# A change to a kernel

A Trainium2 kernel in raw Bass. Each change is traced through the code before it is run; then its result is given, and at the end why.

## The inputs

From the reference program:

~~~python
D_MODEL = 1024
BATCH = 1
SEQ = 256
DEPTH = 2
DEC_BATCH = 8
DEC_SEQ = 1
PAST_LEN = 2048
PAGE_SIZE = 128
N_EVEN = (DEPTH + 1) // 2
N_ODD = DEPTH // 2
SSD_HEAD_DIM = 64
SSD_HEADS = 16
D_SSD = SSD_HEADS * SSD_HEAD_DIM
SSD_GROUPS = 4
SSD_HEADS_PER_GROUP = SSD_HEADS // SSD_GROUPS
SSD_STATE = 128
SSD_CONV = 4
SSD_CHUNK = 128
SSD_CONV_DIM = D_SSD + 2 * SSD_GROUPS * SSD_STATE
DT_MIN = 0.001
DT_MAX = 0.1
GMLP_CHUNK = 128
GMLP_GROUPS = 8
D_GMLP = D_MODEL
GMLP_GROUP_DIM = D_GMLP // GMLP_GROUPS
IN_DIM = D_SSD + SSD_CONV_DIM + SSD_HEADS + 2 * D_GMLP
MIX_DIM = D_SSD + D_GMLP
D_CONF = D_MODEL
CONF_KERNEL = 31
D_FF = 2816
N_EXPERTS = 8
TOP_K = 2
RMS_EPS = 1e-6
LN_EPS = 1e-5
kernel_name = "hybrid_ssd_gmlp_conformer_moe_step"
~~~

The reference program's inputs, by name, type and shape:

~~~text
x_prompt: float32 [1, 256, 1024]
x_sample: float32 [8, 1, 1024]
state_ssm: float32 [1, 8, 16, 64, 128]
state_ssd_conv: float32 [1, 8, 3, 2048]
state_conf_conv: float32 [1, 8, 30, 1024]
norm_mix_even: float32 [1, 1024]
w_in_even: float32 [1, 1024, 5136]
ssd_conv_w: float32 [1, 4, 2048]
ssd_conv_b: float32 [1, 2048]
ssd_dt_bias: float32 [1, 16]
ssd_a_log: float32 [1, 16]
ssd_d: float32 [1, 16]
ssd_norm: float32 [1, 1024]
gmlp_ln_g: float32 [1, 1024]
gmlp_ln_b: float32 [1, 1024]
gmlp_w_s: float32 [1, 8, 128, 128]
gmlp_b_s: float32 [1, 8, 128]
w_out_even: float32 [1, 2048, 1024]
norm_ffn_even: float32 [1, 1024]
ffn_w_gate: float32 [1, 1024, 2816]
ffn_w_up: float32 [1, 1024, 2816]
ffn_w_down: float32 [1, 2816, 1024]
norm_mix_odd: float32 [1, 1024]
conf_w1: float32 [1, 1024, 2048]
conf_b1: float32 [1, 2048]
conf_dw_w: float32 [1, 31, 1024]
conf_dw_b: float32 [1, 1024]
conf_ln_g: float32 [1, 1024]
conf_ln_b: float32 [1, 1024]
conf_w2: float32 [1, 1024, 1024]
conf_b2: float32 [1, 1024]
norm_ffn_odd: float32 [1, 1024]
moe_router: float32 [1, 1024, 8]
moe_w_gate: float32 [1, 8, 1024, 2816]
moe_w_up: float32 [1, 8, 1024, 2816]
moe_w_down: float32 [1, 8, 2816, 1024]
final_norm: float32 [1024]
~~~

## The kernel

This version passes the check below. Parts that the changes do not touch are left out, as marked.

~~~python
from contextlib import ExitStack
import concourse.bass as bass
from concourse import mybir
F32 = mybir.dt.float32
I32 = mybir.dt.int32
ALU = mybir.AluOpType
ACT = mybir.ActivationFunctionType
AX = mybir.AxisListType
P = 128
D = 1024
DC = D // P
TP = 256
TS = 8
T = TP + TS
BLK = 3
ROWS = (P, P, TS)
XBC = 16
HEADS = 16
HD = 64
# ... lines 20 to 23 left out
EXP = 8
SEQ_RANK = (0, 4, 1, 5, 2, 3, 6, 7)
SEQ_CAP = (128, 64, 96, 64, 96, 96, 64, 64)
REPS = {64: 1, 96: 2, 128: 2}
STATIC = 7
XROUNDS = 4
PIECES = 24
# ... lines 31 to 36 stand in the diff
KC = 31
POOL_CHUNKS = ()
# ... lines 39 to 43 left out
ITEMS = 1 + EXP * XROUNDS
# ... lines 45 to 57 left out
def psum_tiles():
    out = []
    def add(name, *drained):
        out.append((name, drained))
# ... lines 62 to 119 left out
    for c in range(DC):
        add(("fd", c), ("res_ready", 8 + c + 1))
# ... lines 122 to 125 left out
        add(("taps", c), ("cc_taps", n + 1))
    for i in range(2):
# ... lines 128 to 139 stand in the diff
    out = []
    for s in range(EXP + 1):
        cap = SEQ_CAP[min(s, EXP - 1)]
        def use(*banks):
            got = tuple(at[b - 4] if b in banks else None for b in (4, 5))
            for b in banks:
                at[b - 4] += 1
# ... lines 147 to 161 left out
USES = bank_uses()
# ... lines 163 to 167 left out
def build(nc, i, o):
    TILES = psum_tiles()
    NUM = {name: n for n, (name, _) in enumerate(TILES)}
    RING = 7
    ctx = ExitStack()
    with ctx:
# ... lines 174 to 176 left out
        def sem(name):
            if name not in sems:
                sems[name] = ctx.enter_context(nc.semaphore(name))
            return sems[name]
        for _, drained in TILES:
# ... lines 182 to 186 left out
        XT = XTt[:, :].rearrange("p (c t) -> p c t", c=DC)
        H = Ht[:, :].rearrange("p (c t) -> p c t", c=DC)
        ident = sb("ident", P)
        ones = sb("ones", P)
# ... lines 191 to 195 left out
        par = sb("par", 512)
        iota = sb("iota", P)
        iota64 = sb("iota64", P)
        rstd = sb("rstd", T)
        muS = sb("muS", T)
        eps = sb("eps", 2)
# ... lines 202 to 204 left out
        def reg(at, n):
            return region[:, at:at + n]
# ... lines 207 to 258 left out
        SQ2 = reg(5808, DC * T).rearrange("p (c t) -> p c t", c=DC)
# ... lines 260 to 271 left out
        htok = reg(0, 3072).rearrange("p (k d) -> p k d", k=BLK)
# ... lines 273 to 278 left out
        acc = reg(8704, 3072).rearrange("p (k d) -> p k d", k=BLK)
        ysb = reg(11776, 1024)
        xg = reg(12800, 1024).rearrange("p (c j) -> p c j", c=DC)
        Sel = reg(13824, BLK * P).rearrange("p (k j) -> p k j", k=BLK)
        SelG = reg(14208, BLK * P).rearrange("p (k j) -> p k j", k=BLK)
        SelGT = reg(14592, BLK * P)
        sgm = reg(14976, 2 * QCH).rearrange("p (s j) -> p s j", s=2)
        rt = reg(15680, 1408)
        L = rt[:, 0:24]
        rank = rt[:, 24:48]
        m1 = rt[:, 48:72]
        m2 = rt[:, 72:96]
        mask = rt[:, 96:120]
# ... lines 292 to 312 stand in the diff
        over = rt[:, 1012:1020]
        pm = rt[:, 1020:1044]
        gm = rt[:, 1044:1068]
        perm = rt[:, 1072:1136]
        pt1 = rt[:, 1136:1328]
        fgain = reg(17088, 1024)
        SelX = Ht[:, 0:BLK * P].rearrange("p (k j) -> p k j", k=BLK)
        SelXT = Ht[:, BLK * P:2 * BLK * P]
        iota32 = reg(20416, P)
# ... lines 322 to 324 left out
        def tile(name):
            return psum[NUM[name] % RING]
        def filled(eng, name):
            eng.wait_ge(sem("psum_full"), NUM[name] + 1)
# ... lines 329 to 341 left out
        STEP = {}
# ... lines 343 to 358 left out
        wrt = sb("wrt", DC * EXP)
        bc = lambda ap, axis, shape: ap.unsqueeze(axis).broadcast_to(shape)
        block = ctx.enter_context(nc.Block())
        @block.sync
        def _(sp):
# ... lines 364 to 435 left out
            def expert(e, seq, begun=True):
# ... lines 437 to 439 left out
                def load_up(n, k):
                    for j in range(2):
                        for m, w in ((0, g), (1, u)):
                            at = n + 2 * j + m
                            slot = at % 8
                            if begun or at >= 8:
                                sp.wait_ge(sem("w_used"), seq * PIECES + (at - 7))
# ... lines 447 to 479 left out
        def _(pool):
            g = nc.gpsimd
            order = [0]
            def then(ins):
                order[0] += 1
                ins.then_inc(sem("pool_step"), 1)
                pool.wait_ge(sem("pool_step"), order[0])
            then(g.memset(ident[:, :], 0.0))
            g.affine_select(out=ident[:, :], in_=ident[:, :], compare_op=ALU.not_equal, fill=1.0, base=0,
                            pattern=[[-1, P]], channel_multiplier=1).then_inc(sem("ident_ready"), 1)
            g.memset(ones[:, :], 1.0).then_inc(sem("ones_ready"), 1)
            then(g.memset(esel, 0.0))
            g.affine_select(out=esel.rearrange("h c (s m) -> h c s m", s=2),
                            in_=esel.rearrange("h c (s m) -> h c s m", s=2), compare_op=ALU.not_equal, fill=1.0,
                            base=0, pattern=[[-2, DC], [-1, 2], [0, HD]],
                            channel_multiplier=1).then_inc(sem("esel_ready"), 1)
            then(g.memset(bsel, 0.0))
            g.affine_select(out=bsel, in_=bsel, compare_op=ALU.not_equal, fill=1.0, base=0,
                            pattern=[[-1, TS], [0, P]], channel_multiplier=1).then_inc(sem("const_ready"), 1)
            then(g.memset(upper[:, :], 1.0))
            g.affine_select(out=upper[:, :], in_=upper[:, :], compare_op=ALU.is_ge, fill=0.0, base=0,
                            pattern=[[1, P]], channel_multiplier=-1).then_inc(sem("const_ready"), 1)
            then(g.memset(supper[:, :], 1.0))
            g.affine_select(out=supper[:, :], in_=supper[:, :], compare_op=ALU.is_gt, fill=0.0, base=0,
                            pattern=[[1, P]], channel_multiplier=-1).then_inc(sem("const_ready"), 1)
            then(g.memset(negm[:, :], 0.0))
            g.affine_select(out=negm[:, :], in_=negm[:, :], compare_op=ALU.is_ge, fill=NEG_BIG, base=0,
                            pattern=[[1, P]], channel_multiplier=-1).then_inc(sem("const_ready"), 1)
            g.iota(iota[:, :], pattern=[[1, P]], base=0, channel_multiplier=0,
                   allow_small_or_imprecise_dtypes=True).then_inc(sem("const_ready"), 1)
            g.iota(iota64[:, :], pattern=[[0, 2], [1, P // 2]], base=0, channel_multiplier=0,
                   allow_small_or_imprecise_dtypes=True).then_inc(sem("const_ready"), 1)
            pool.wait_ge(sem("ws_loaded"), 16)
            g.affine_select(out=wsn, in_=wsn, compare_op=ALU.is_ge, fill=0.0, base=0,
                            pattern=[[0, DC], [-1, P]], channel_multiplier=1).then_inc(sem("wsn_ready"), 1)
# ... lines 515 to 523 left out
            def decay(b):
                pool.wait_ge(sem(f"st_loaded{b % 4}"), 16 * (b // 4 + 1))
                s = st[:, b % 4]
                g.tensor_tensor(s, s, bc(drv[:, :, 8 + b], 2, [P, DC, NST]), ALU.mult).then_inc(sem("st_decayed"), 1)
            decay(0)
            decay(1)
            for b in range(TS):
# ... lines 531 to 534 left out
                    pool.wait_ge(sem("sy_mul"), b)
                    load_state(b + 3)
# ... lines 537 to 542 stand in the diff
                last = g.tensor_tensor(ctmp[:, 240 * c:240 * (c + 1)].rearrange("p (b k) -> p b k", b=TS), ccbv[:, c],
                                       bc(wt[:, c, :], 1, [P, TS, 30]), ALU.mult)
            last.then_inc(sem("ctmp_ready"), 1)
            for n, c in enumerate(POOL_CHUNKS):
                pool.wait_ge(sem("ca_ready"), c + 1)
                dst = CC[:, c, 0:TP]
                w = [par[:, COL["conf_dw_w"] + 8 * k + c:COL["conf_dw_w"] + 8 * k + c + 1] for k in range(KC)]
                b = COL["conf_dw_b"] + c
                then(g.tensor_scalar(dst, ca[:, c, 0:TP], w[0], par[:, b:b + 1], ALU.mult, ALU.add))
                for k in range(1, KC):
                    then(g.tensor_scalar(ptmp[:, k % 2], ca[:, c, k:k + TP], w[k], 1.0, ALU.mult, ALU.mult))
                    ins = g.tensor_tensor(dst, dst, ptmp[:, k % 2], ALU.add)
                    if k < KC - 1:
# ... lines 556 to 575 stand in the diff
                pool.wait_ge(sem(f"st_stored{b}"), 32)
            pool.wait_ge(sem("crow_stored"), 32)
# ... lines 578 to 583 left out
        def _(act):
# ... lines 585 to 588 left out
            act.dma_start(xtk[0:TS, 2, :], i["x_sample"].rearrange("b s d -> (b s) d")).then_inc(sem("x_loaded"), 16)
            def square(k, c, SQ):
                if k == 0:
                    act.wait_ge(sem("xT_ready"), 6)
# ... lines 593 to 605 stand in the diff
                filled(act, ("wsT", k))
                a.activation(wsT[:, 512 * k:512 * (k + 1)], tile(("wsT", k))[:, :], ACT.Copy).then_inc(
# ... lines 608 to 625 left out
            a.activation(dtm, dtm, ACT.Ln, bias=ones[:, 0:1]).then_inc(sem("dt_act"), 1)
# ... lines 627 to 636 left out
            a.activation(dtx[0:TS, 16:32], adt[0:TS, 32:48], ACT.Exp).then_inc(sem("sda_ready"), 1)
# ... lines 638 to 645 left out
            for c in range(DC):
# ... lines 647 to 650 left out
                if c == 3:
                    for k in range(2):
                        filled(act, ("sBC", k))
                        a.activation(sBC[:, 512 * k:512 * (k + 1)], tile(("sBC", k))[0:TS, :], ACT.Copy).then_inc(
# ... lines 655 to 657 left out
            for k in range(DC):
                filled(act, ("u", k))
# ... lines 660 to 665 stand in the diff
            root("lnv_var", 1)
            act.wait_ge(sem("tot_ready"), 2)
# ... lines 668 to 672 left out
            for k in range(2):
                filled(act, ("vrow", k))
                a.activation(vrows[:, 512 * k:512 * (k + 1)], tile(("vrow", k))[0:TS, :], ACT.Copy).then_inc(
# ... lines 676 to 700 left out
                a.activation(fsto[:, 512 * k:512 * (k + 1)], tile(("fst", k))[:, :], ACT.Copy).then_inc(
                    sem("fst_ready"), 1)
# ... lines 703 to 708 stand in the diff
            for g in range(GR):
                filled(act, ("gn", g))
                if g >= 2:
                    act.wait_ge(sem("yn_ready"), 2 * g - 2)
                a.activation((rstd, muS)[g % 2][:, :], tile(("gn", g))[:, 0:T], ACT.Sqrt, scale=1.0 / 256,
                             bias=eps[:, 0:1]).then_inc(sem("gn_read"), 1)
            for c in range(DC):
                square(1, c, SQ2)
# ... lines 717 to 726 left out
            for k in range(4):
# ... lines 728 to 733 stand in the diff
            def diagonal(n):
# ... lines 735 to 738 left out
                a.activation(diag[:, n % DIAGS, :], ident[:, :], ACT.Copy, scale=par[:, w:w + 1]).then_inc(
                    sem("diag_ready"), 1)
            for c in range(DC):
# ... lines 742 to 745 left out
                a.activation(sgb[:, c % 2, :], tile(("cg", c))[:, 0:T], ACT.Sigmoid,
                             bias=par[:, bcol:bcol + 1]).then_inc(sem("sg_ready"), 1)
                for n in range(8 * c, min(8 * c + 8, DIAGS)):
                    diagonal(n)
            for n, c in enumerate(PE_CHUNKS):
# ... lines 751 to 754 left out
                a.activation(CC[:, c, 0:TP], tile(("taps", c))[:, 0:TP], ACT.Identity, bias=par[:, b:b + 1]).then_inc(
# ... lines 756 to 759 left out
                    sem("crw_ready"), 1)
# ... lines 761 to 766 stand in the diff
            root("lnc_var", 1)
            for c in range(DC):
                act.wait_ge(sem("cc_norm"), c + 1)
# ... lines 770 to 783 stand in the diff
                    act.wait_ge(sem("moe_zero"), 1)
# ... lines 785 to 790 stand in the diff
                act.wait_ge(sem("t_full4"), n4 + 1)
                a.activation(xg[:, 0:4, 0:cap], psum[4][:, 0:4 * cap].rearrange("p (c j) -> p c j", c=4),
                             ACT.Copy).then_inc(sem("t_free4"), 1)
            def moe_item(s, t):
                cap = SEQ_CAP[s]
# ... lines 796 to 847 left out
            moe_xg(SEQ_CAP[0], 0)
            for s in range(STATIC):
                moe_item(s, 0)
            act.wait_ge(sem("rounds_ready"), 1)
# ... lines 852 to 857 stand in the diff
                act.wait_ge(sem("t_free5"), items * STEP5 + (USES[EXP]["start"][1] - STEP5 + k + 1))
                a.activation(fsq[0:n, :], acc[0:n, k, :], ACT.Square, accum_out=ssum[0:n, k:k + 1]).then_inc(
                    sem("fin_sq"), 1)
                act.wait_ge(sem("fin_sq"), k + 1)
                a.activation(ssum[0:n, k:k + 1], ssum[0:n, k:k + 1], ACT.Sqrt, scale=1.0 / D,
                             bias=eps[0:n, 0:1]).then_inc(sem("fin_root"), 1)
            yp = o["y_prompt"][0].rearrange("(k p) d -> p k d", p=P)
            for k in range(BLK):
                act.wait_ge(sem("out_ready"), k + 1)
                dst = yp[:, k] if k < 2 else o["y_sample"].rearrange("b s d -> (b s) d")
                act.dma_start(dst, acc[0:ROWS[k], k, :]).then_inc(sem("y_stored"), 16)
        @block.vector
        def _(dve):
            v = nc.vector
            order = [0]
            def then(ins):
                order[0] += 1
                ins.then_inc(sem("dve_step"), 1)
                dve.wait_ge(sem("dve_step"), order[0])
            def after(ins):
                order[0] += 1
                ins.then_inc(sem("dve_step"), 1)
            def reach():
                dve.wait_ge(sem("dve_step"), order[0])
            def col(name, c):
                return par[:, COL[name] + c:COL[name] + c + 1]
            def norm(k, gain):
                dve.wait_ge(sem("stat_read"), STATS.index(f"norm{k}") + 1)
                then(v.reciprocal(rstd[:, :], rstd[:, :]))
                for c in range(DC):
                    v.scalar_tensor_tensor(out=H[:, c, :], in0=XT[:, c, :], scalar=col(gain, c), in1=rstd[:, :],
                                           op0=ALU.mult, op1=ALU.mult).then_inc(sem("h_ready"), 1)
            v.memset(eps[:, 0:1], RMS_EPS).then_inc(sem("eps_ready"), 1)
            v.memset(eps[:, 1:2], LN_EPS).then_inc(sem("eps_ready"), 1)
# ... lines 892 to 894 left out
            for k in range(6):
# ... lines 896 to 898 left out
                v.tensor_copy(XT[:, 4 * (k % 2):4 * (k % 2) + 4, P * (k // 2):P * (k // 2) + n], src).then_inc(
                    sem("xT_ready"), 1)
            filled(dve, "par")
            v.tensor_copy(par[:, 0:192], tile("par")[:, 0:192]).then_inc(sem("par_ready"), 1)
            v.tensor_copy(par[:, 256:504], tile("par")[:, 256:504]).then_inc(sem("par_ready"), 1)
# ... lines 904 to 931 left out
            v.tensor_tensor(xs, xs, bc(par[:, cb0:cb0 + XBC], 2, [P, XBC, TS]), ALU.add).then_inc(
# ... lines 933 to 937 left out
            v.tensor_tensor(dxv[:, 0:2], dps[:, 0:2], bc(dbias, 1, [P, 2, HEADS]), ALU.add).then_inc(sem("dt_raw"), 1)
            v.tensor_tensor(dxv[0:TS, 2], dps[0:TS, 2], dbias[0:TS, :], ALU.add).then_inc(sem("dt_raw"), 1)
# ... lines 940 to 943 left out
            v.scalar_tensor_tensor(out=adt.rearrange("p (k h) -> p k h", k=BLK),
                                   in0=dta.rearrange("p (k h) -> p k h", k=BLK), scalar=-1.0,
                                   in1=bc(arep, 1, [P, BLK, HEADS]), op0=ALU.mult, op1=ALU.mult).then_inc(
                sem("adt_ready"), 1)
            def layer_norm_mean(name, src, dst_sem):
                dve.wait_ge(sem("stat_full"), STATS.index(name) + 1)
                v.tensor_scalar(muS[:, :], STAT[:, 0:T], 1.0 / D, None, ALU.mult).then_inc(sem("stat_read"), 1)
                dve.wait_ge(sem("stat_read"), STATS.index(name) + 1)
# ... lines 952 to 954 left out
                dve.wait_ge(sem("stat_read"), STATS.index(name) + 1)
# ... lines 956 to 992 left out
            for c in range(DC):
                then(v.scalar_tensor_tensor(out=GV[:, c, :], in0=GV[:, c, :], scalar=col("gmlp_ln_g", c),
                                            in1=rstd[:, :], op0=ALU.mult, op1=ALU.mult))
                v.tensor_scalar(GV[:, c, :], GV[:, c, :], col("gmlp_ln_b", c), None, ALU.add).then_inc(
# ... lines 997 to 1015 left out
            v.tensor_tensor(hd(xw0), hd(xdt[:, 0]), bc(wend[:, 0:16], 2, [P, HEADS, HD]), ALU.mult).then_inc(
                sem("xw_ready"), 1)
            dve.wait_ge(sem("crow_stored"), 32)
            v.tensor_tensor(hd(xf[:, 0]), hd(xdt[:, 0]), bc(wfin, 2, [P, HEADS, HD]), ALU.mult).then_inc(
                sem("xf_ready"), 1)
            v.tensor_tensor(hd(xf[:, 1]), hd(xdt[:, 1]), bc(wend[:, 16:32], 2, [P, HEADS, HD]), ALU.mult).then_inc(
# ... lines 1022 to 1069 left out
            for g in range(GR):
                root = (rstd, muS)[g % 2]
                dve.wait_ge(sem("gn_read"), g + 1)
                then(v.reciprocal(root[:, :], root[:, :]))
                for r in range(2):
                    c = 2 * g + r
# ... lines 1076 to 1082 stand in the diff
                    if bias:
                        ins = v.scalar_tensor_tensor(out=XT[:, c, :], in0=src, scalar=col(bias, c), in1=XT[:, c, :],
                                                     op0=ALU.add, op1=ALU.add)
# ... lines 1086 to 1091 stand in the diff
            for f in range(FC):
                filled(dve, ("fu", f))
# ... lines 1094 to 1096 left out
            residual(1, "fd")
            norm(2, "norm_mix_odd")
# ... lines 1099 to 1116 left out
            def taps(limit):
                while limit and (chains or waiting):
                    while waiting and len(chains) < 2:
                        chains.append((waiting.pop(0), 0, 0))
# ... lines 1121 to 1124 left out
            for c in range(DC):
# ... lines 1126 to 1139 left out
                if c in DVE_CHUNKS:
                    waiting.append(c)
# ... lines 1142 to 1147 left out
            layer_norm_mean("lnc_mean", CC, "cc_cent")
            dve.wait_ge(sem("cc_cent"), DC)
# ... lines 1150 to 1209 stand in the diff
            then(v.tensor_tensor(ej(pt1[:, 0:64]), ej(perm), k8a(eidx), ALU.mult))
# ... lines 1211 to 1236 stand in the diff
            then(v.tensor_reduce(nrf[:, 0:1], over, AX.X, ALU.max))
            for r in range(XROUNDS):
                after(v.tensor_scalar(nrf[:, 1 + r:2 + r], nrf[:, 0:1], float(SEQ_CAP[EXP - 1] * r), None,
                                      ALU.is_gt))
            reach()
            then(v.tensor_reduce(nrf[:, 5:6], nrf[:, 1:1 + XROUNDS], AX.X, ALU.add))
# ... lines 1243 to 1248 stand in the diff
                v.tensor_copy(xg[:, 4:8, 0:cap], psum[5][:, 0:4 * cap].rearrange("p (c j) -> p c j", c=4)).then_inc(
                    sem("t_free5"), 1)
            def gates_turned(n4, n5=None):
                dve.wait_ge(sem("t_full4"), n4 + 1)
                v.tensor_copy(SelGT[:, :], psum[4][:, 0:BLK * P]).then_inc(sem("t_free4"), 1)
                if n5 is not None:
# ... lines 1255 to 1311 left out
            dve.wait_ge(sem("acc_ready"), 6)
# ... lines 1313 to 1329 left out
        def _(pe):
            mm, tr = nc.tensor.matmul, nc.tensor.transpose
            turn = [0]
            def claim(name):
                n = turn[0]
                assert TILES[n][0] == name, (TILES[n][0], name)
                turn[0] += 1
                if n >= RING:
                    for s, value in TILES[n - RING][1]:
                        pe.wait_ge(sem(s), value)
                return psum[n % RING]
            def done(ins):
                ins.then_inc(sem("psum_full"), 1)
# ... lines 1343 to 1353 left out
            def stat(name, ready, first, SQ, c, n=DC):
                k = STATS.index(name)
                if c == 0 and k:
                    pe.wait_ge(sem("stat_read"), k)
                pe.wait_ge(sem(ready), first + c + 1)
                ins = mm(STAT[:, 0:T], ones[:, :], SQ[:, c, :], start=c == 0, stop=c == n - 1)
                if c == n - 1:
                    ins.then_inc(sem("stat_full"), 1)
# ... lines 1362 to 1542 left out
            for n in range(AHEAD):
                w = weights(("out", 256 * (n // 2))).rearrange("p (c n) -> p c n", c=XBC)
                at = NUM[("wo", n)]
                for sname, value in TILES[at - RING][1]:
                    pe.wait_ge(sem(sname), value)
# ... lines 1548 to 1607 left out
            for n, c in enumerate(PE_CHUNKS):
# ... lines 1609 to 1617 left out
                if n == 0:
                    pe.wait_ge(sem("stat_read"), STATS.index("lnc_mean"))
# ... lines 1620 to 1622 left out
            for k in range(2):
                ps = claim(("crw", k))
                for j in range(4):
                    ins = tr(ps[0:38, P * j:P * (j + 1)], ca[:, 4 * k + j, TP:TP + 38], ident[:, :])
# ... lines 1627 to 1664 stand in the diff
                mm(ps[:, 8 * k:8 * k + 8], supper[:, :], mask[:, 8 * k:8 * k + 8], start=True, stop=k == 0)
                for b in range(k):
                    mm(ps[:, 8 * k:8 * k + 8], ones[:, :], mask[:, 8 * b:8 * b + 8], start=False, stop=b == k - 1)
# ... lines 1668 to 1673 stand in the diff
                for half, n in enumerate((n4, n5)):
                    if not isinstance(n, int) or n:
                        pe.wait_ge(sem(f"t_free{4 + half}"), n)
                    for c in range(4):
                        d = 4 * half + c
                        for b in range(BLK):
                            ins = mm(psum[4 + half][:, cap * c:cap * (c + 1)], htok[:, b, P * d:P * (d + 1)],
                                     Sel[:, b, 0:cap], start=b == 0, stop=b == BLK - 1)
                    ins.then_inc(sem(f"t_full{4 + half}"), 1)
            def turn_gates(value, n4, n5=None):
                pe.wait_ge(sem("selg_ready"), value)
# ... lines 1685 to 1693 left out
            def scatter(cap, value, selT, n4, n5):
                pe.wait_ge(sem("ysb_lo"), value)
                pe.wait_ge(sem("ysb_hi"), value)
                pe.wait_ge(sem("t_free4"), selT + 1)
                for b in range(BLK):
# ... lines 1699 to 1710 left out
                    for h, at in enumerate((n4, n5)):
                        pe.wait_ge(sem(f"t_free{4 + h}"), at + b)
# ... lines 1713 to 1719 left out
            def moe_item(s, t):
# ... lines 1721 to 1743 left out
                def up_mid(k, n):
                    for j in range(2):
# ... lines 1746 to 1759 left out
                        for c in range(4):
                            for m in range(2):
                                for r in range(2):
                                    at = 64 * m + 32 * r
# ... lines 1764 to 1846 left out
STATS = ("norm0", "lnv_mean", "lnv_var", "norm1", "norm2", "lnc_mean", "lnc_var", "norm3")
# ... lines 1848 to 1862 left out
    arrays, ins, outs = {}, {}, {}
# ... lines 1864 to 1866 left out
        ins[name] = nc.dram_tensor(f"in_{name}_dram", a.shape, _mybir.dt.from_np(a.dtype), kind="ExternalInput").ap()
# ... lines 1868 to 1872 left out
~~~

## The check

Each version is built for the chip and then run in the instruction-level simulator with its race detector on. The run must end, and the outputs must be finite and agree with the reference within bounds. A version can fail by a data race, a semaphore race, a deadlock, NaN or inf, wrong values, a read of memory that it has not written, or a refusal by the build. The simulator fills memory that was never written with NaN and refuses most reads of bytes that still belong to an earlier tile.

## Change 1, to the kernel above

~~~diff
--- before.py
+++ after.py
@@ -31,6 +31,7 @@
 MSLOT = 3072
 QCH = 352
 QALL = 4 * QCH
+XT2 = (0, 2, 4, 1, 3, 5)
 DBLK = ((0, 2), (2, 5), (5, 8), (8, 11))
 GATE_DONE = (3, 7, 13, 17)
 UP_DONE = (4, 8, 14, 18)
@@ -128,12 +129,16 @@
         add(("crw", i), ("crw_ready", i + 1))
     for c in range(DC):
         add(("w2", c), ("res_ready", 16 + c + 1))
-    for i in range(6):
+        if c == 1:
+            add("lg", ("lg_ready", 2))
+    for i in range(3):
         add(("xt2", i), ("acc_ready", i + 1))
-    add("lg", ("lg_ready", 2))
+    add("rtok", ("rtok_ready", 2))
+    add("pos", ("pos_ready", 2))
     for i in range(6):
         add(("ht", i), ("htok_ready", i + 1))
-    add("pos", ("pos_ready", 1))
+    for i in range(3, 6):
+        add(("xt2", i), ("acc_ready", i + 1))
     return out
 def bank_uses():
     at = [1, 1]
@@ -292,21 +297,22 @@
         tmp24 = rt[:, 120:144]
         v12 = rt[:, 144:150]
         gt12 = rt[:, 150:162]
-        valid = rt[:, 162:165]
+        rtok = rt[:, 162:165]
         cnt = rt[:, 165:173]
         nrf = rt[:, 173:179]
         cmp1 = rt[:, 192:384]
         cmp2 = rt[:, 384:576]
-        ltm = rt[:, 576:640]
+        ltm = reg(20544, 64)
+        valid = reg(20608, 3)
         posm = rt[:, 640:664]
         gate = rt[:, 664:688]
         NT = EXP + EXP * XROUNDS + 1
         ptab = rt[:, 700:700 + 3 * NT].rearrange("p (k n) -> p k n", k=BLK)
         gtab = rt[:, 830:830 + 3 * NT].rearrange("p (k n) -> p k n", k=BLK)
         ssum = rt[:, 960:963]
-        eidx = rt[:, 964:972]
-        seqr = rt[:, 972:980]
-        capv = rt[:, 980:988]
+        eidx = reg(20612, 8)
+        seqr = reg(20620, 8)
+        capv = reg(20628, 8)
         key = rt[:, 988:996]
         rank8 = rt[:, 996:1004]
         ordf = rt[:, 1004:1012]
@@ -537,6 +543,20 @@
                 if b + 2 < TS:
                     decay(b + 2)
             pool.wait_ge(sem("ccb_ready"), 4)
+            then(g.memset(ltm, 1.0))
+            g.affine_select(out=ltm.rearrange("p (e j) -> p e j", e=EXP), in_=ltm.rearrange("p (e j) -> p e j", e=EXP),
+                            compare_op=ALU.is_gt, fill=0.0, base=0, pattern=[[1, EXP], [-1, EXP]],
+                            channel_multiplier=0).then_inc(sem("route_const"), 1)
+            then(g.memset(valid, 1.0))
+            g.affine_select(out=valid[:, 2:3], in_=valid[:, 2:3], compare_op=ALU.is_gt, fill=0.0, base=TS,
+                            pattern=[[0, 1]], channel_multiplier=-1).then_inc(sem("route_const"), 1)
+            g.iota(eidx, pattern=[[1, EXP]], base=0, channel_multiplier=0,
+                   allow_small_or_imprecise_dtypes=True).then_inc(sem("route_const"), 1)
+            for s in range(EXP):
+                g.memset(seqr[:, s:s + 1], float(SEQ_RANK[s])).then_inc(sem("route_const"), 1)
+                g.memset(capv[:, s:s + 1], float(SEQ_CAP[s])).then_inc(sem("route_const"), 1)
+            g.iota(iota32, pattern=[[0, 4], [1, P // 4]], base=64, channel_multiplier=0,
+                   allow_small_or_imprecise_dtypes=True).then_inc(sem("route_const"), 1)
             pool.wait_ge(sem("par_ready"), 2)
             wt = par[:, 256:256 + 240].rearrange("p (k c) -> p c k", c=DC)
             for c in range(DC):
@@ -556,20 +576,6 @@
                         then(ins)
                 ins.then_inc(sem("cc_pool"), 1)
             pool.wait_ge(sem("res_ready"), 24)
-            then(g.memset(ltm, 1.0))
-            g.affine_select(out=ltm.rearrange("p (e j) -> p e j", e=EXP), in_=ltm.rearrange("p (e j) -> p e j", e=EXP),
-                            compare_op=ALU.is_gt, fill=0.0, base=0, pattern=[[1, EXP], [-1, EXP]],
-                            channel_multiplier=0).then_inc(sem("route_const"), 1)
-            then(g.memset(valid, 1.0))
-            g.affine_select(out=valid[:, 2:3], in_=valid[:, 2:3], compare_op=ALU.is_gt, fill=0.0, base=TS,
-                            pattern=[[0, 1]], channel_multiplier=-1).then_inc(sem("route_const"), 1)
-            g.iota(eidx, pattern=[[1, EXP]], base=0, channel_multiplier=0,
-                   allow_small_or_imprecise_dtypes=True).then_inc(sem("route_const"), 1)
-            for s in range(EXP):
-                g.memset(seqr[:, s:s + 1], float(SEQ_RANK[s])).then_inc(sem("route_const"), 1)
-                g.memset(capv[:, s:s + 1], float(SEQ_CAP[s])).then_inc(sem("route_const"), 1)
-            g.iota(iota32, pattern=[[0, 4], [1, P // 4]], base=64, channel_multiplier=0,
-                   allow_small_or_imprecise_dtypes=True).then_inc(sem("route_const"), 1)
             pool.dma_start(fgain[:, :], i["final_norm"].rearrange("(a n) -> a n", a=1).broadcast_to([P, D])).then_inc(
                 sem("fgain_loaded"), 16)
             for b in range(4):
@@ -593,13 +599,16 @@
                 else:
                     act.wait_ge(sem("res_ready"), 8 * (k - 1) + c + 1)
                 a.activation(SQ[:, c, :], XT[:, c, :], ACT.Square).then_inc(sem("sq_ready"), 1)
+            def load_root_table():
+                a.activation(par[:, 508:509], eps[:, 0:1], ACT.Sqrt)
             def root(name, e):
                 act.wait_ge(sem("stat_full"), STATS.index(name) + 1)
                 a.activation(rstd[:, :], STAT[:, 0:T], ACT.Sqrt, scale=1.0 / D, bias=eps[:, e:e + 1]).then_inc(
                     sem("stat_read"), 1)
+            act.wait_ge(sem("eps_ready"), 2)
+            load_root_table()
             for c in range(DC):
                 square(0, c, SQ0)
-            act.wait_ge(sem("eps_ready"), 2)
             root("norm0", 0)
             act.wait_ge(sem("wsn_ready"), 1)
             for k in range(2):
@@ -660,6 +669,7 @@
                 a.activation(U[:, k, :], tile(("u", k))[:, 0:T], ACT.Gelu_apprx_tanh).then_inc(sem("u_ready"), 1)
                 if k < 4:
                     sample_bc(4 + k)
+            load_root_table()
             for c in range(DC):
                 act.wait_ge(sem("gv_cent"), c + 1)
                 a.activation(SQ1[:, c, :], GV[:, c, :], ACT.Square).then_inc(sem("vsq_ready"), 1)
@@ -703,6 +713,7 @@
             act.wait_ge(sem("fst_ready"), 2)
             act.dma_start(o["ssm_prompt"][0, 0].rearrange("(c r) p n -> (r p) c n", r=2),
                           fsto.rearrange("p (c n) -> p c n", c=DC)).then_inc(sem("fst_stored"), 16)
+            load_root_table()
             for c in range(DC):
                 act.wait_ge(sem("gated"), c + 1)
                 a.activation(SQ1[:, c, :], Z[:, c, :], ACT.Square).then_inc(sem("gsq_ready"), 1)
@@ -728,6 +739,7 @@
                 filled(act, ("cbT", k))
                 a.activation(ccb[:, 480 * k:480 * (k + 1)], tile(("cbT", k))[:, 0:480], ACT.Copy).then_inc(
                     sem("ccb_ready"), 1)
+            load_root_table()
             for c in range(DC):
                 square(2, c, SQ2)
             root("norm2", 0)
@@ -761,6 +773,7 @@
             act.wait_ge(sem("crw_ready"), 2)
             act.dma_start(o["conf_conv_prompt"][0, 0], crw[0:30, :]).then_inc(sem("crw_stored"), 16)
             act.dma_start(o["conf_conv_sample"][0, :, 29, :], crw[30:38, :]).then_inc(sem("crw_stored"), 16)
+            load_root_table()
             for c in range(DC):
                 act.wait_ge(sem("cc_cent"), c + 1)
                 a.activation(SQ2[:, c, :], CC[:, c, :], ACT.Square).then_inc(sem("csq_ready"), 1)
@@ -770,14 +783,18 @@
                 gcol, bcol = COL["conf_ln_g"] + c, COL["conf_ln_b"] + c
                 a.activation(CC[:, c, :], CC[:, c, :], ACT.Silu, bias=par[:, bcol:bcol + 1],
                              scale=par[:, gcol:gcol + 1]).then_inc(sem("cc_ready"), 1)
+            load_root_table()
             for c in range(DC):
                 square(3, c, SQ2)
             root("norm3", 0)
-            for k in range(6):
-                filled(act, ("xt2", k))
+            def residual_rows(m):
+                filled(act, ("xt2", m))
+                k = XT2[m]
                 n = ROWS[k // 2]
-                a.activation(acc[0:n, k // 2, 512 * (k % 2):512 * (k % 2) + 512], tile(("xt2", k))[0:n, :],
+                a.activation(acc[0:n, k // 2, 512 * (k % 2):512 * (k % 2) + 512], tile(("xt2", m))[0:n, :],
                              ACT.Copy).then_inc(sem("acc_ready"), 1)
+            for m in range(3):
+                residual_rows(m)
             for k in range(6):
                 filled(act, ("ht", k))
                 if k == 4:
@@ -785,6 +802,8 @@
                 n = ROWS[k // 2]
                 a.activation(htok[0:n, k // 2, 512 * (k % 2):512 * (k % 2) + 512], tile(("ht", k))[0:n, :],
                              ACT.Copy).then_inc(sem("htok_ready"), 1)
+            for m in range(3, 6):
+                residual_rows(m)
             act.wait_ge(sem("gate_diff"), 1)
             a.activation(gt12[:, 0:3], v12[:, 0:3], ACT.Exp).then_inc(sem("gate_exp"), 1)
             def moe_xg(cap, n4):
@@ -852,6 +871,7 @@
             items = act.value_load(tint[0:1, 0:1], min_val=1, max_val=ITEMS)
             with act.Fori(0, items) as t:
                 moe_item(STATIC, t)
+            load_root_table()
             for k in range(BLK):
                 n = ROWS[k]
                 act.wait_ge(sem("t_free4"), items * STEP4 + (USES[EXP]["start"][0] - STEP4 + k + 2))
@@ -1076,7 +1096,7 @@
                     ins = v.scalar_tensor_tensor(out=Z[:, c, :], in0=Z[:, c, :], scalar=col("ssd_norm", c),
                                                  in1=root[:, :], op0=ALU.mult, op1=ALU.mult)
                     ins.then_inc(sem("yn_ready"), 1)
-            def residual(k, name, bias=None):
+            def residual(k, name, bias=None, gain=None):
                 for c in range(DC):
                     filled(dve, (name, c))
                     src = tile((name, c))[:, 0:T]
@@ -1086,6 +1106,10 @@
                     else:
                         ins = v.tensor_tensor(XT[:, c, :], XT[:, c, :], src, ALU.add)
                     ins.then_inc(sem("res_ready"), 1)
+                    if gain:
+                        dve.wait_ge(sem("res_ready"), 8 * k + c + 1)
+                        v.tensor_scalar(H[:, c, :], XT[:, c, :], col(gain, c), None, ALU.mult).then_inc(
+                            sem("h_ready"), 1)
                 dve.wait_ge(sem("res_ready"), 8 * k + 8)
             residual(0, "wo")
             norm(1, "norm_ffn_even")
@@ -1150,60 +1174,44 @@
             layer_norm_rstd("lnc_var")
             for c in range(DC):
                 v.tensor_tensor(CC[:, c, :], CC[:, c, :], rstd[:, :], ALU.mult).then_inc(sem("cc_norm"), 1)
-            residual(2, "w2", "conf_b2")
-            norm(3, "norm_ffn_odd")
-            after(v.memset(htok[:, 2, :], 0.0))
-            after(v.memset(rt[:, 700:953], -1000.0))
-            then(v.memset(L, 0.0))
-            v.memset(gtab.rearrange("p k n -> p (k n)"), 0.0).then_inc(sem("moe_zero"), 1)
-            dve.wait_ge(sem("moe_zero"), 1)
+            v.memset(htok[:, 2, :], 0.0).then_inc(sem("moe_zero"), 1)
+            after(v.memset(rtok, 0.0))
+            after(v.memset(L, 0.0))
+            residual(2, "w2", "conf_b2", "norm_ffn_odd")
+            reach()
+            dve.wait_ge(sem("route_const"), 4 + 2 * EXP)
             filled(dve, "lg")
             v.tensor_copy(L[:, 0:16], tile("lg")[:, 0:16]).then_inc(sem("lg_ready"), 1)
             v.tensor_copy(L[0:TS, 16:24], tile("lg")[0:TS, 16:24]).then_inc(sem("lg_ready"), 1)
             dve.wait_ge(sem("lg_ready"), 2)
-            dve.wait_ge(sem("route_const"), 2)
             c1 = cmp1.rearrange("p (k e j) -> p k e j", k=BLK, e=EXP)
             c2 = cmp2.rearrange("p (k e j) -> p k e j", k=BLK, e=EXP)
             Lv = L.rearrange("p (k e) -> p k e", k=BLK)
-            for k in range(BLK):
-                lj = bc(Lv[:, k], 1, [P, EXP, EXP])
-                le = bc(Lv[:, k], 2, [P, EXP, EXP])
-                then(v.tensor_tensor(c1[:, k], lj, le, ALU.is_gt))
-                then(v.tensor_tensor(c2[:, k], lj, le, ALU.is_equal))
-                then(v.tensor_tensor(c2[:, k], c2[:, k], ltm.rearrange("p (e j) -> p e j", e=EXP), ALU.mult))
+            lj = bc(Lv, 2, [P, BLK, EXP, EXP])
+            le = bc(Lv, 3, [P, BLK, EXP, EXP])
+            then(v.tensor_tensor(c2, lj, le, ALU.is_equal))
+            after(v.tensor_tensor(c1, lj, le, ALU.is_gt))
+            then(v.tensor_tensor(c2, c2, bc(ltm.rearrange("p (e j) -> p e j", e=EXP), 1, [P, BLK, EXP, EXP]), ALU.mult))
             then(v.tensor_tensor(cmp1, cmp1, cmp2, ALU.add))
             then(v.tensor_reduce(rank, cmp1.rearrange("p (m j) -> p m j", j=EXP), AX.X, ALU.add))
             k8 = lambda ap: ap.rearrange("p (k e) -> p k e", k=BLK)
             vb = bc(valid, 2, [P, BLK, EXP])
-            then(v.tensor_scalar(m1, rank, 0.0, None, ALU.is_equal))
-            then(v.tensor_scalar(m2, rank, 1.0, None, ALU.is_equal))
-            then(v.tensor_tensor(k8(m1), k8(m1), vb, ALU.mult))
-            then(v.tensor_tensor(k8(m2), k8(m2), vb, ALU.mult))
-            v.tensor_tensor(mask, m1, m2, ALU.add).then_inc(sem("mask_ready"), 1)
-            then(v.tensor_tensor(tmp24, L, m1, ALU.mult))
-            then(v.tensor_reduce(v12[:, 3:6], k8(tmp24), AX.X, ALU.add))
-            then(v.tensor_tensor(tmp24, L, m2, ALU.mult))
-            then(v.tensor_reduce(v12[:, 0:3], k8(tmp24), AX.X, ALU.add))
-            v.tensor_tensor(v12[:, 0:3], v12[:, 0:3], v12[:, 3:6], ALU.subtract).then_inc(sem("gate_diff"), 1)
-            dve.wait_ge(sem("gate_exp"), 1)
-            then(v.tensor_scalar(gt12[:, 3:6], gt12[:, 0:3], 1.0, None, ALU.add))
-            then(v.reciprocal(gt12[:, 6:9], gt12[:, 3:6]))
-            then(v.tensor_tensor(gt12[:, 9:12], gt12[:, 0:3], gt12[:, 6:9], ALU.mult))
-            then(v.tensor_tensor(k8(m1), k8(m1), bc(gt12[:, 6:9], 2, [P, BLK, EXP]), ALU.mult))
-            then(v.tensor_tensor(k8(m2), k8(m2), bc(gt12[:, 9:12], 2, [P, BLK, EXP]), ALU.mult))
-            then(v.tensor_tensor(gate, m1, m2, ALU.add))
+            v.scalar_tensor_tensor(out=k8(mask), in0=k8(rank), scalar=1.5, in1=vb, op0=ALU.is_lt, op1=ALU.mult).then_inc(
+                sem("mask_ready"), 1)
+            after(v.scalar_tensor_tensor(out=k8(m1), in0=k8(rank), scalar=0.0, in1=vb, op0=ALU.is_equal, op1=ALU.mult))
+            after(v.scalar_tensor_tensor(out=k8(m2), in0=k8(rank), scalar=1.0, in1=vb, op0=ALU.is_equal, op1=ALU.mult))
+            filled(dve, "rtok")
+            v.reciprocal(rtok[:, 0:2], tile("rtok")[:, 0:2]).then_inc(sem("rtok_ready"), 1)
+            v.reciprocal(rtok[0:TS, 2:3], tile("rtok")[0:TS, 2:3]).then_inc(sem("rtok_ready"), 1)
             filled(dve, "pos")
             dve.wait_ge(sem("mask_ready"), 1)
-            after(v.tensor_copy(cnt, tile("pos")[:, 24:32]))
-            v.tensor_scalar(posm, tile("pos")[:, 0:24], 1000.0, None, ALU.add).then_inc(sem("pos_ready"), 1)
-            reach()
-            dve.wait_ge(sem("pos_ready"), 1)
-            then(v.tensor_tensor(posm, posm, mask, ALU.mult))
             k8a = lambda ap: bc(ap, 1, [P, EXP, EXP])
             k8b = lambda ap: bc(ap, 2, [P, EXP, EXP])
             ej = lambda ap: ap.rearrange("p (e j) -> p e j", e=EXP)
-            dve.wait_ge(sem("route_const"), 4 + 2 * EXP)
-            then(v.scalar_tensor_tensor(out=key, in0=cnt, scalar=8.0, in1=eidx, op0=ALU.mult, op1=ALU.subtract))
+            then(v.scalar_tensor_tensor(out=key, in0=tile("pos")[:, 24:32], scalar=8.0, in1=eidx, op0=ALU.mult,
+                                        op1=ALU.subtract))
+            v.scalar_tensor_tensor(out=posm, in0=tile("pos")[:, 0:24], scalar=1000.0, in1=mask, op0=ALU.add,
+                                   op1=ALU.mult).then_inc(sem("pos_ready"), 1)
             then(v.tensor_tensor(ej(pt1[:, 0:64]), k8a(key), k8b(key), ALU.is_gt))
             then(v.tensor_reduce(rank8, ej(pt1[:, 0:64]), AX.X, ALU.add))
             then(v.tensor_tensor(ej(perm), k8a(rank8), k8b(seqr), ALU.is_equal))
@@ -1211,26 +1219,28 @@
             then(v.tensor_reduce(ordf, ej(pt1[:, 0:64]), AX.X, ALU.add))
             v.tensor_copy(tint[0:1, 2:10], ordf[0:1, :]).then_inc(sem("ord_ready"), 1)
             pk = pt1.rearrange("p (k e j) -> p k e j", k=BLK, e=EXP)
-            for k in range(BLK):
-                after(v.tensor_tensor(pk[:, k], ej(perm), k8a(posm[:, 8 * k:8 * k + 8]), ALU.mult))
-            reach()
+            pe4 = bc(ej(perm), 1, [P, BLK, EXP, EXP])
+            dve.wait_ge(sem("pos_ready"), 1)
+            then(v.tensor_tensor(pk, pe4, bc(k8(posm), 2, [P, BLK, EXP, EXP]), ALU.mult))
+            after(v.memset(rt[:, 700:829], -1000.0))
             then(v.tensor_reduce(pm, pt1.rearrange("p (m j) -> p m j", j=EXP), AX.X, ALU.add))
             then(v.tensor_scalar(ptab[:, :, 0:EXP], k8(pm), -1000.0, None, ALU.add))
+            dve.wait_ge(sem("rtok_ready"), 2)
             def select(cap, at):
                 for b in range(BLK):
-                    ins = v.tensor_scalar(Sel[:, b, 0:cap], iota[:, 0:cap], ptab[:, b, at], None, ALU.is_equal)
+                    ins = v.tensor_scalar(Sel[:, b, 0:cap], iota[:, 0:cap], ptab[:, b, at], rtok[:, b:b + 1],
+                                          ALU.is_equal, ALU.mult)
                 ins.then_inc(sem("sel_ready"), 1)
             select(SEQ_CAP[0], slice(0, 1))
-            for k in range(BLK):
-                after(v.tensor_tensor(pk[:, k], ej(perm), k8a(gate[:, 8 * k:8 * k + 8]), ALU.mult))
-            reach()
-            then(v.tensor_reduce(gm, pt1.rearrange("p (m j) -> p m j", j=EXP), AX.X, ALU.add))
-            for r in range(XROUNDS + 1):
-                after(v.tensor_copy(gtab[:, :, EXP * r:EXP * (r + 1)], k8(gm)))
-            for r in range(XROUNDS):
-                after(v.scalar_tensor_tensor(out=ptab[:, :, EXP * (r + 1):EXP * (r + 2)], in0=k8(pm),
-                                             scalar=-1000.0 - float(SEQ_CAP[EXP - 1] * r), in1=bc(capv, 1, [P, BLK, EXP]), op0=ALU.add,
-                                             op1=ALU.subtract))
+            v.tensor_copy(cnt, tile("pos")[:, 24:32]).then_inc(sem("pos_ready"), 1)
+            then(v.tensor_tensor(tmp24, L, m1, ALU.mult))
+            then(v.tensor_reduce(v12[:, 3:6], k8(tmp24), AX.X, ALU.add))
+            then(v.tensor_tensor(tmp24, L, m2, ALU.mult))
+            then(v.tensor_reduce(v12[:, 0:3], k8(tmp24), AX.X, ALU.add))
+            then(v.tensor_tensor(v12[:, 0:3], v12[:, 0:3], v12[:, 3:6], ALU.subtract))
+            v.tensor_tensor(v12[:, 0:3], v12[:, 0:3], rtok, ALU.mult).then_inc(sem("gate_diff"), 1)
+            then(v.memset(gtab.rearrange("p k n -> p (k n)"), 0.0))
+            dve.wait_ge(sem("pos_ready"), 2)
             then(v.tensor_tensor(ej(pt1[:, 0:64]), ej(perm), k8a(cnt), ALU.mult))
             then(v.tensor_reduce(over, ej(pt1[:, 0:64]), AX.X, ALU.add))
             then(v.tensor_tensor(over, over, capv, ALU.subtract))
@@ -1243,6 +1253,21 @@
             after(v.tensor_scalar(tint[0:1, 0:1], nrf[0:1, 5:6], float(EXP), 1.0, ALU.mult, ALU.add))
             reach()
             v.tensor_scalar(tint[0:1, 1:2], nrf[0:1, 5:6], 1.0, None, ALU.add).then_inc(sem("rounds_ready"), 1)
+            dve.wait_ge(sem("gate_exp"), 1)
+            then(v.tensor_scalar(gt12[:, 3:6], gt12[:, 0:3], 1.0, None, ALU.add))
+            then(v.reciprocal(gt12[:, 6:9], gt12[:, 3:6]))
+            then(v.tensor_tensor(gt12[:, 9:12], gt12[:, 0:3], gt12[:, 6:9], ALU.mult))
+            then(v.tensor_tensor(k8(m1), k8(m1), bc(gt12[:, 6:9], 2, [P, BLK, EXP]), ALU.mult))
+            then(v.tensor_tensor(k8(m2), k8(m2), bc(gt12[:, 9:12], 2, [P, BLK, EXP]), ALU.mult))
+            then(v.tensor_tensor(gate, m1, m2, ALU.add))
+            then(v.tensor_tensor(pk, pe4, bc(k8(gate), 2, [P, BLK, EXP, EXP]), ALU.mult))
+            then(v.tensor_reduce(gm, pt1.rearrange("p (m j) -> p m j", j=EXP), AX.X, ALU.add))
+            for r in range(XROUNDS + 1):
+                after(v.tensor_copy(gtab[:, :, EXP * r:EXP * (r + 1)], k8(gm)))
+            for r in range(XROUNDS):
+                after(v.scalar_tensor_tensor(out=ptab[:, :, EXP * (r + 1):EXP * (r + 2)], in0=k8(pm),
+                                             scalar=-1000.0 - float(SEQ_CAP[EXP - 1] * r), in1=bc(capv, 1, [P, BLK, EXP]), op0=ALU.add,
+                                             op1=ALU.subtract))
             reach()
             def moe_xg(cap, n5):
                 dve.wait_ge(sem("t_full5"), n5 + 1)
@@ -1627,38 +1652,45 @@
                 done(ins)
             for c in range(DC):
                 stat("lnc_var", "csq_ready", 0, SQ2, c)
+            wr = wrt[:, :].rearrange("p (c n) -> p c n", c=DC)
+            lg = []
+            def logits(c):
+                if c == 0:
+                    lg.append(claim("lg"))
+                    pe.wait_ge(sem("router_loaded"), 16)
+                pe.wait_ge(sem("h_ready"), 3 * DC + c + 1)
+                for k in range(BLK):
+                    n = ROWS[k]
+                    ins = mm(lg[0][0:n, 8 * k:8 * k + 8], H[:, c, P * k:P * k + n], wr[:, c, :], start=c + k == 0,
+                             stop=c == DC - 1)
+                return ins
             for s in range(2):
                 w = weights(("conf2", s))[:, 0:4096].rearrange("p (c n) -> p c n", c=DC)
                 for j in range(4):
                     project(("w2", 4 * s + j), w, P * j, DC, CC, ("cc_ready", 0) if s + j == 0 else None)
                     if 4 * s + j:
                         stat("norm3", "sq_ready", 24, SQ2, 4 * s + j - 1)
-            stat("norm3", "sq_ready", 24, SQ2, DC - 1)
-            pe.wait_ge(sem("res_ready"), 24)
-            for k in range(6):
-                ps = claim(("xt2", k))
+                        logits(4 * s + j - 1)
+            def residual_rows(m):
+                ps = claim(("xt2", m))
+                k = XT2[m]
+                pe.wait_ge(sem("res_ready"), 20 + 4 * (k % 2))
                 n = ROWS[k // 2]
                 for j in range(4):
                     c = 4 * (k % 2) + j
                     ins = tr(ps[0:n, P * j:P * (j + 1)], XT[:, c, P * (k // 2):P * (k // 2) + n], ident[:, :])
                 done(ins)
-            pe.wait_ge(sem("h_ready"), 4 * DC)
-            pe.wait_ge(sem("router_loaded"), 16)
-            ps = claim("lg")
-            wr = wrt[:, :].rearrange("p (c n) -> p c n", c=DC)
+            residual_rows(0)
+            stat("norm3", "sq_ready", 24, SQ2, DC - 1)
+            done(logits(DC - 1))
+            residual_rows(1)
+            residual_rows(2)
+            pe.wait_ge(sem("stat_read"), len(STATS))
+            ps = claim("rtok")
             for k in range(BLK):
                 n = ROWS[k]
-                for c in range(DC):
-                    ins = mm(ps[0:n, 8 * k:8 * k + 8], H[:, c, P * k:P * k + n], wr[:, c, :], start=c == 0,
-                             stop=c == DC - 1)
+                ins = mm(ps[0:n, k:k + 1], rstd[0:1, P * k:P * k + n], ones[0:1, 0:1], start=True, stop=True)
             done(ins)
-            for k in range(6):
-                ps = claim(("ht", k))
-                n = ROWS[k // 2]
-                for j in range(4):
-                    c = 4 * (k % 2) + j
-                    ins = tr(ps[0:n, P * j:P * (j + 1)], H[:, c, P * (k // 2):P * (k // 2) + n], ident[:, :])
-                done(ins)
             pe.wait_ge(sem("mask_ready"), 1)
             ps = claim("pos")
             for k in range(BLK):
@@ -1668,6 +1700,15 @@
             for b in range(BLK):
                 ins = mm(ps[:, 24:32], ones[:, :], mask[:, 8 * b:8 * b + 8], start=b == 0, stop=b == BLK - 1)
             done(ins)
+            for k in range(6):
+                ps = claim(("ht", k))
+                n = ROWS[k // 2]
+                for j in range(4):
+                    c = 4 * (k % 2) + j
+                    ins = tr(ps[0:n, P * j:P * (j + 1)], H[:, c, P * (k // 2):P * (k // 2) + n], ident[:, :])
+                done(ins)
+            for m in range(3, 6):
+                residual_rows(m)
             assert turn[0] == len(TILES)
             def gather(cap, value, n4, n5):
                 pe.wait_ge(sem("sel_ready"), value)
~~~

### Trace

1. Hunks in diff order.
 - `XT2 = (0, 2, 4, 1, 3, 5)`: new index order for the residual-row transposes.
 - `psum_tiles`: "lg" now sits after ("w2", 1); xt2 0..2, "rtok", "pos", ht 0..5, xt2 3..5 follow w2. "pos" drains at `pos_ready` 2.
 - Region map: `rtok` takes the old `valid` columns; `ltm`, `valid`, `eidx`, `seqr`, `capv` move to region 20544..20635.
 - Pool: the route constants and `iota32` move from after `res_ready` 24 to after `ccb_ready` 4.
 - ScalarE: `load_root_table` writes `par[:, 508:509]` at seven places; the `eps_ready` wait moves up; `residual_rows(m)` splits the xt2 drain 3 + 3.
 - VectorE: `residual` gains `gain` and writes H per chunk, replacing `norm(3, ...)`; the `htok` and `L` memsets move up; routing is vectorised; the row factor `rtok` scales Sel and the gate difference; the gate work moves later.
 - TensorE: `logits(c)` is interleaved with w2 and norm3; `residual_rows(0)` precedes the last stat and `logits(DC - 1)`; new "rtok" matmuls; "pos" precedes ht.

2. Claim order against TILES. TensorE claims w2 0 and w2 1; then `logits(0)`, reached at `4 * s + j` = 1, claims "lg"; then w2 2..7, xt2 0, xt2 1, xt2 2, rtok, pos, ht 0..5, xt2 3..5. The list has exactly that order, so `assert TILES[n][0] == name` and `assert turn[0] == len(TILES)` hold.

3. Ring numbers. Let B = NUM[("w2", 0)]. Then w2 1 = B+1, lg = B+2, w2 2 = B+3, w2 3 = B+4, w2 4 = B+5, w2 5 = B+6, w2 6 = B+7, w2 7 = B+8, xt2 0 = B+9, xt2 1 = B+10, xt2 2 = B+11, rtok = B+12, pos = B+13. RING is 7, so xt2 0 reuses the bank of tile B+2, which is "lg".

4. Does the late `done` of "lg" break the count? `filled` waits for `psum_full` >= NUM + 1, while the increments come in completion order. The claim of "lg" is early, but its only `done` is `done(logits(DC - 1))`, after xt2 0. Each of the other tiles gives one increment; the body of `project` is not printed, but one `done` per tile is what the NUM + 1 convention requires.
 - After w2 0 the count is B+1, after w2 1 it is B+2.
 - After w2 2 it is B+3, while `filled(dve, ("w2", 2))` needs B+4. That is met only after w2 3.
 - In the middle: w2 5 (B+6) needs B+7; after w2 5 the count is B+6, after w2 6 it is B+7.
 - Last: w2 7 (B+8) needs B+9; after w2 7 the count is B+8.
 So from w2 2 on, VectorE runs one tile late, and w2 7 can be read only after one further `done`.

5. Does that lag alone stop the loop? After w2 3, TensorE runs `stat("norm3", ..., 2)`, which needs the square of chunk 2, hence `res_ready` 16 + 3, hence w2 2 filled. The count is B+4 by then, as needed. After w2 7, stat and logits for chunk 6 need w2 6 filled, B+8; met. Claims: w2 7 at B+8 reuses tile B+1 and waits for `res_ready` 18, met by chunk 1. The loop itself ends.

6. The next TensorE step is `residual_rows(0)`, starting with `claim(("xt2", 0))`. Here n = B+9 and n >= RING, so the loop `for s, value in TILES[n - RING][1]` takes TILES[B+2] = "lg" with `("lg_ready", 2)`. TensorE waits for `lg_ready` >= 2 before it issues any of xt2 0, the last stat, or `done(logits(DC - 1))`.

7. Who raises `lg_ready`? Only the two copies `v.tensor_copy(L[:, 0:16], ...)` and `v.tensor_copy(L[0:TS, 16:24], ...)` on VectorE. In that queue they follow `residual(2, "w2", "conf_b2", "norm_ffn_odd")`. At c = 7 that residual does `filled(dve, ("w2", 7))`, which needs `psum_full` >= B+9. The count is B+8 (step 4). The increment that would reach B+9 is xt2 0's `done`, which lies behind TensorE's wait. VectorE waits for TensorE, TensorE for VectorE.

8. Could another increment open the cycle? `psum_full` is raised by `done` on TensorE only, and TensorE is blocked at the claim. Even if the count reached B+9, the chain would still not be sound: VectorE would pass `filled(dve, "lg")` (B+3 needed) with `logits(7)` not yet issued, so the logits would be incomplete. ScalarE cannot help: it waits for `res_ready` 24 in `square(3, 7, SQ2)`. Pool waits at `pool.wait_ge(sem("res_ready"), 24)`. The block closes on every schedule.

9. Remaining places. Rank ties: in `c1`, the first broadcast `bc(Lv, 2, ...)` has shape [P, 3, 8, 8] and indexes by j, the second by e, so `is_gt` counts larger logits as before. `pe4` and the posm and gate broadcasts match `pk`. These have a partition dimension and three free ones; legal in form.

10. "lg" accumulation: `start=c + k == 0`. By the Trainium skill's PSUM page, the first-matmul flag clears the bank's bits on the written quadrants, here all four, and later matmuls on clear bits overwrite. The k = 1 and k = 2 groups use other columns, so their c = 0 writes overwrite. No fault.

11. "rtok": `rstd[0:1, ...]` against `ones[0:1, 0:1]` puts the root at column k of each row. It waits for all eight `stat_read`, so rstd is written; the later `reciprocal` reads PSUM and writes SBUF. `posm` reads one PSUM tensor and one SBUF tensor, which is permitted. `mask_ready` is waited for before its reads.

12. `load_root_table` reads `eps[:, 0:1]` after `eps_ready` 2, and column 508 lies outside the par copies 0:192 and 256:504. No printed reader uses it.

13. Moved constants: who else uses region 20416..20635 when Pool writes it after `ccb_ready` 4? The other views there are in lines left out; this stays open. The early `htok[:, 2, :]` memset at region 2048..3071 likewise depends on where CC and others lie, which is not printed.

14. Weighing. The cycle of steps 6 and 7 follows from printed lines and holds on every schedule: xt2 0's claim waits for the drain of "lg", whose final matmuls come later in the same TensorE queue, and w2 7's reader waits for a count that only xt2 0's `done` supplies. The layout questions of step 13 are merely possible. The forecast is a deadlock at TensorE's claim of ("xt2", 0).

Verdict before the run: it deadlocks (chance of passing: 4 in 100).

### Result

The version deadlocked.

~~~text
DeadlockException: Deadlock detected!
simulate(): machine quiescent with 16 timeline(s) still parked — deadlock:
  core 0 I-1521: parked on SemWait { wait: SyncWait { sync_type: semaphore, id: 128, ant_name: Some("res_ready"), wait_mode: sem_ge_imm, wait_value: Some(24), wait_reg: None }, receive_overhead_ns: 8 }
  core 0 I-172: parked on SemWait { wait: SyncWait { sync_type: semaphore, id: 163, ant_name: Some("ord_ready"), wait_mode: sem_ge_imm, wait_value: Some(1), wait_reg: None }, receive_overhead_ns: 0 }
  core 0 I-3016: parked on SemWait { wait: SyncWait { sync_type: semaphore, id: 159, ant_name: Some("psum_full"), wait_mode: sem_ge_imm, wait_value: Some(222), wait_reg: None }, receive_overhead_ns: 7 }
[cut]
~~~

## Trying a fix

Steps 4 to 7 found it: the wait for `psum_full` 222 in I-3016 fits VectorE's for ("w2", 7), and 24 is `res_ready` (rest cut). The repair can count "lg" early, signal its end apart, and free xt2 0 from its bank. Bank 4 then likely needs `acc_ready` 6.

~~~diff
--- before.py
+++ after.py
@@ -130,5 +130,5 @@
     for c in range(DC):
         add(("w2", c), ("res_ready", 16 + c + 1))
-        if c == 1:
+        if c == 2:
             add("lg", ("lg_ready", 2))
     for i in range(3):
@@ -1181,5 +1181,5 @@
             reach()
             dve.wait_ge(sem("route_const"), 4 + 2 * EXP)
-            filled(dve, "lg")
+            dve.wait_ge(sem("lg_full"), 1)
             v.tensor_copy(L[:, 0:16], tile("lg")[:, 0:16]).then_inc(sem("lg_ready"), 1)
             v.tensor_copy(L[0:TS, 16:24], tile("lg")[0:TS, 16:24]).then_inc(sem("lg_ready"), 1)
@@ -1664,4 +1664,6 @@
                     ins = mm(lg[0][0:n, 8 * k:8 * k + 8], H[:, c, P * k:P * k + n], wr[:, c, :], start=c + k == 0,
                              stop=c == DC - 1)
+                if c == 0:
+                    done(ins)
                 return ins
             for s in range(2):
@@ -1671,5 +1673,6 @@
                     if 4 * s + j:
                         stat("norm3", "sq_ready", 24, SQ2, 4 * s + j - 1)
-                        logits(4 * s + j - 1)
+                        if 4 * s + j > 1:
+                            logits(4 * s + j - 2)
             def residual_rows(m):
                 ps = claim(("xt2", m))
@@ -1681,7 +1684,8 @@
                     ins = tr(ps[0:n, P * j:P * (j + 1)], XT[:, c, P * (k // 2):P * (k // 2) + n], ident[:, :])
                 done(ins)
+            logits(DC - 2)
             residual_rows(0)
             stat("norm3", "sq_ready", 24, SQ2, DC - 1)
-            done(logits(DC - 1))
+            logits(DC - 1).then_inc(sem("lg_full"), 1)
             residual_rows(1)
             residual_rows(2)
@@ -1711,4 +1715,5 @@
                 residual_rows(m)
             assert turn[0] == len(TILES)
+            pe.wait_ge(sem("acc_ready"), 6)
             def gather(cap, value, n4, n5):
                 pe.wait_ge(sem("sel_ready"), value)
~~~

With "lg" counted at `logits(0)`, every `psum_full` number matches its tile, and xt2 0 now reuses the bank of ("w2", 2). Its successor xt2 1 waits for `lg_ready` after all logits are issued. `lg_full` costs one more semaphore. The added `acc_ready` wait covers xt2 5 in bank 4 before the first gather. The main risk is the unprinted aliases of the moved constants and the early memsets, which the deadlock may have hidden. Chance of passing: 66 in 100.

The patched version stopped with an error in the simulator.

~~~text
RuntimeError: I-5805: start=False matmul into ps6 outside an open accumulation group in that PSUM bank (none started, already stopped, or the data belongs to another group): missing start=True?
~~~

### A second try, on top of the first

The deadlock is gone; an accumulation fault that it hid now shows. With ("w2", 7) at 221, ("w2", 0) is 213 and "lg" 216, and 216 % 7 = 6, so `ps6` is likely the bank of "lg". There `logits(c)` cycles through three column groups with `start=c + k == 0` and `stop=c == DC - 1`. Only k = 0 ever starts. Blocks 1 and 2 first write columns 8:16 and 16:24 with `start=False`, and at c = 7 the stop of block 0 precedes their last matmuls. The message does not tell which of them I-5805 is; the change's interleaved start and stop flags bring both. A repair must keep one group open in the bank at a time, each with its own start and stop. Block 0 can stay interleaved with w2; blocks 1 and 2 must follow whole.

~~~diff
--- before.py
+++ after.py
@@ -1655,14 +1655,13 @@
             wr = wrt[:, :].rearrange("p (c n) -> p c n", c=DC)
             lg = []
-            def logits(c):
-                if c == 0:
+            def logits(c, k=0):
+                if c + k == 0:
                     lg.append(claim("lg"))
                     pe.wait_ge(sem("router_loaded"), 16)
                 pe.wait_ge(sem("h_ready"), 3 * DC + c + 1)
-                for k in range(BLK):
-                    n = ROWS[k]
-                    ins = mm(lg[0][0:n, 8 * k:8 * k + 8], H[:, c, P * k:P * k + n], wr[:, c, :], start=c + k == 0,
-                             stop=c == DC - 1)
-                if c == 0:
+                n = ROWS[k]
+                ins = mm(lg[0][0:n, 8 * k:8 * k + 8], H[:, c, P * k:P * k + n], wr[:, c, :], start=c == 0,
+                         stop=c == DC - 1)
+                if c + k == 0:
                     done(ins)
                 return ins
@@ -1687,5 +1686,9 @@
             residual_rows(0)
             stat("norm3", "sq_ready", 24, SQ2, DC - 1)
-            logits(DC - 1).then_inc(sem("lg_full"), 1)
+            logits(DC - 1)
+            for k in range(1, BLK):
+                for c in range(DC):
+                    ins = logits(c, k)
+            ins.then_inc(sem("lg_full"), 1)
             residual_rows(1)
             residual_rows(2)
~~~

Each block of logits now starts, accumulates and stops before the next opens, the order that the passing kernel used. A later start clears only written-bits, so finished columns keep their data. "lg" still gives exactly one `psum_full` increment, and `lg_full` follows the last matmul. The counts are unchanged. The remaining risk lies in the unprinted region aliases and in the later routing and expert stages, which no run has yet reached. Chance of passing: 66 in 100.

The patched version passed the check.

The pass confirms that the deadlock and the group error are gone; it was not run on a chip. The patch adds more order than needed: blocks 1 and 2 lose their overlap with w2. The second try asked too much with "each with its own start and stop" and "blocks 1 and 2 must follow whole": one group over all three blocks, with one start on the first matmul and one stop, would do. Its sentence that the flags "bring both" faults is false as well: only the early stop is a fault. The `acc_ready` wait guessed at left-out lines, and no run tested it alone.

## Why change 1 failed

A tile that is claimed early and completed late breaks a ring with one counter. `filled` in the printed kernel waits for a tile's number plus one, so every `done` has to come in tile order, and no claim may reuse a bank ahead of the work that lets it drain. Before the change "lg" was claimed, filled and completed in one piece, which kept both rules.

The runs showed a second fault. The check refuses a `start=False` matmul once the group has stopped. At c = 7 the stop of block 0 came before the last matmuls of blocks 1 and 2, which fits the message. The first run rules out the first writes: VectorE's wait for 222 shows that the `done` of ("w2", 7) had come, and TensorE issues `logits(0)` to `logits(5)` before that, with the same flags and no refusal. The `start=False` first writes to columns 8:16 and 16:24 are sound by the PSUM page of the Trainium skill, which the trace used: they find cleared bits and overwrite. That page also says that a stop has no observable effect on hardware, so this second fault belongs to the check.

On a chip. A chip would hang too: by the code's own waits each engine needs the other first. Not run on a chip.

The trace in hindsight. The forecast was right. Steps 4, 6 and 7 decided it, and their numbers hold when recounted. Step 10 found no fault in the accumulation of "lg". Its account of the bits holds for a chip, but it looked at `start` alone and missed the check's rule on `stop`, which showed only once the deadlock was gone. Step 4 assumed one `done` per tile in `project`, whose body is left out; the results agree with this. Step 13's layout doubt on region 20416..20635 and the early `htok[:, 2, :]` memset was left open; those lines are unchanged in the patched version, so the simulator found no fault there, which settles nothing about a chip.

To carry over. When a ring counts completions in one semaphore and readers wait for tile number plus one, check that each tile's `done` comes in tile order whenever a change interleaves a long-lived tile, and that no claim reusing its bank stands before the work that drains it. Where groups share a bank, trace `stop` as well as `start`.
